# Seven-product scheme extended from the gate/up GEMMs to the FFN down projection, with accumulating DMA into the DRAM residual

A Trainium2 kernel in Tile, reviewed for correctness before it was run.

## The reference

~~~python
import math
import jax, jax.numpy as jnp
from jax import lax
import numpy as np
D_MODEL = 2048
BATCH = 1
SEQ = 256
DEPTH = 1
CHUNK = 64
NORM_EPS = 1e-6
GDN_HEADS = 8
GDN_HEAD_DIM = 128
GDN_WIDTH = GDN_HEADS * GDN_HEAD_DIM
GDN_CONV = 4
ATT_HEADS = 8
ATT_HEAD_DIM = 128
ATT_WIDTH = ATT_HEADS * ATT_HEAD_DIM
ATT_LEFT_CHUNKS = 8
BAND = (ATT_LEFT_CHUNKS + 1) * CHUNK
REL_MAX = 256
REL_SIZE = REL_MAX + CHUNK
D_FF = 5504
IN_SPLIT = (GDN_WIDTH, GDN_WIDTH, GDN_WIDTH, GDN_WIDTH, GDN_HEADS, GDN_HEADS,
            ATT_WIDTH, ATT_WIDTH, ATT_WIDTH, D_MODEL, D_MODEL)
IN_WIDTH = sum(IN_SPLIT)
kernel_name = "hybrid_gdn_chunkattn_macaron_block"
def rms_norm(x, w):
    xf = x.astype(jnp.float32)
    y = xf * lax.rsqrt(jnp.mean(xf * xf, axis=-1, keepdims=True) + NORM_EPS)
    return (y * w.astype(jnp.float32)).astype(x.dtype)
def l2_norm(x):
    return x * lax.rsqrt(jnp.sum(x * x, axis=-1, keepdims=True) + NORM_EPS)
def swiglu(h, w_gate, w_up, w_down):
    return (jax.nn.silu(h @ w_gate) * (h @ w_up)) @ w_down
def causal_depthwise_conv_silu(x, w):
    K, C = w.shape
    y = lax.conv_general_dilated(
        x, w[:, None, :].astype(x.dtype), window_strides=(1,), padding=[(K - 1, 0)],
        dimension_numbers=("NWC", "WIO", "NWC"), feature_group_count=C)
    return jax.nn.silu(y)
def gated_delta_rule(q, k, v, g, beta):
    B, H, T, Dk = k.shape
    Dv = v.shape[-1]
    n = T // CHUNK
    q = q.reshape(B, H, n, CHUNK, Dk)
    k = k.reshape(B, H, n, CHUNK, Dk)
    v = v.reshape(B, H, n, CHUNK, Dv)
    g = g.reshape(B, H, n, CHUNK)
    beta = beta.reshape(B, H, n, CHUNK)
    G = jnp.cumsum(g, axis=-1)
    causal = jnp.tril(jnp.ones((CHUNK, CHUNK), dtype=bool))
    strict = jnp.tril(jnp.ones((CHUNK, CHUNK), dtype=bool), k=-1)
    decay = jnp.exp(jnp.where(causal, G[..., :, None] - G[..., None, :], -jnp.inf))
    kb = k * beta[..., None]
    A = jnp.where(strict, jnp.einsum('bhnid,bhnjd->bhnij', kb, k) * decay, 0.0)
    eye = jnp.eye(CHUNK, dtype=A.dtype)
    IA = A + eye
    u = lax.linalg.triangular_solve(IA, v * beta[..., None], left_side=True, lower=True)
    w = lax.linalg.triangular_solve(IA, kb * jnp.exp(G)[..., None], left_side=True, lower=True)
    Aqk = jnp.where(causal, jnp.einsum('bhnid,bhnjd->bhnij', q, k) * decay, 0.0)
    qg = q * jnp.exp(G)[..., None]
    kdec = k * jnp.exp(G[..., -1:] - G)[..., None]
    chunk_decay = jnp.exp(G[..., -1])
    def step(S, inp):
        qg_c, kdec_c, u_c, w_c, aqk_c, cd_c = inp
        v_new = u_c - jnp.einsum('bhid,bhde->bhie', w_c, S)
        o_c = jnp.einsum('bhid,bhde->bhie', qg_c, S) + jnp.einsum('bhij,bhje->bhie', aqk_c, v_new)
        S = S * cd_c[..., None, None] + jnp.einsum('bhid,bhie->bhde', kdec_c, v_new)
        return S, o_c
    xs = tuple(jnp.moveaxis(a, 2, 0) for a in (qg, kdec, u, w, Aqk, chunk_decay))
    S0 = jnp.zeros((B, H, Dk, Dv), dtype=q.dtype)
    _, o = lax.scan(step, S0, xs)
    return jnp.moveaxis(o, 0, 2).reshape(B, H, T, Dv)
def gdn_branch(q, k, v, z, a, b, conv_w, A_log, dt_bias, out_norm_w):
    B, T, _ = q.shape
    qkv = causal_depthwise_conv_silu(jnp.concatenate([q, k, v], axis=-1), conv_w)
    q, k, v = jnp.split(qkv, 3, axis=-1)
    heads = lambda t: t.reshape(B, T, GDN_HEADS, GDN_HEAD_DIM).transpose(0, 2, 1, 3).astype(jnp.float32)
    qh = l2_norm(heads(q)) * (GDN_HEAD_DIM ** -0.5)
    kh = l2_norm(heads(k))
    vh = heads(v)
    g = -jnp.exp(A_log.astype(jnp.float32)) * jax.nn.softplus(a.astype(jnp.float32) + dt_bias.astype(jnp.float32))
    beta = jax.nn.sigmoid(b.astype(jnp.float32))
    o = gated_delta_rule(qh, kh, vh, g.transpose(0, 2, 1), beta.transpose(0, 2, 1))
    o = o.transpose(0, 2, 1, 3)
    zf = z.reshape(B, T, GDN_HEADS, GDN_HEAD_DIM).astype(jnp.float32)
    o = rms_norm(o, out_norm_w) * jax.nn.silu(zf)
    return o.reshape(B, T, GDN_WIDTH).astype(z.dtype)
def chunk_attention_branch(q, k, v, q_norm_w, k_norm_w, rel_bias):
    B, T, _ = q.shape
    n = T // CHUNK
    pad = ATT_LEFT_CHUNKS * CHUNK
    heads = lambda t: t.reshape(B, T, ATT_HEADS, ATT_HEAD_DIM).transpose(0, 2, 1, 3)
    qh = rms_norm(heads(q), q_norm_w).astype(jnp.float32)
    kh = rms_norm(heads(k), k_norm_w).astype(jnp.float32)
    vh = heads(v).astype(jnp.float32)
    def band(t):
        tp = jnp.pad(t, ((0, 0), (0, 0), (pad, 0), (0, 0))).reshape(B, ATT_HEADS, n + ATT_LEFT_CHUNKS, CHUNK, ATT_HEAD_DIM)
        return jnp.stack([tp[:, :, s:s + n] for s in range(ATT_LEFT_CHUNKS + 1)], axis=3).reshape(
            B, ATT_HEADS, n, BAND, ATT_HEAD_DIM)
    k_band = band(kh)
    v_band = band(vh)
    qc = qh.reshape(B, ATT_HEADS, n, CHUNK, ATT_HEAD_DIM)
    s = jnp.einsum('bhnqd,bhnkd->bhnqk', qc, k_band) * (ATT_HEAD_DIM ** -0.5)
    i = jnp.arange(CHUNK)[:, None]
    j = jnp.arange(BAND)[None, :]
    rel_idx = jnp.clip(i - j + pad, -(CHUNK - 1), REL_MAX) + (CHUNK - 1)
    bias = rel_bias.astype(jnp.float32)[:, rel_idx]
    key_pos = (jnp.arange(n)[:, None] - ATT_LEFT_CHUNKS) * CHUNK + jnp.arange(BAND)[None, :]
    valid = key_pos >= 0
    s = jnp.where(valid[:, None, :], s + bias[:, None], -jnp.inf)
    p = jax.nn.softmax(s, axis=-1)
    o = jnp.einsum('bhnqk,bhnkd->bhnqd', p, v_band).reshape(B, ATT_HEADS, T, ATT_HEAD_DIM)
    return o.transpose(0, 2, 1, 3).reshape(B, T, ATT_WIDTH).astype(q.dtype)
def setup_inputs(seed: int = 0) -> dict:
    key = jax.random.key(seed)
    ks = jax.random.split(key, 24)
    f32 = jnp.float32
    L = DEPTH
    nrm = lambda k, shape, fan_in: jax.random.normal(k, shape, f32) * (fan_in ** -0.5)
    gain = lambda k, shape: 1.0 + 0.02 * jax.random.normal(k, shape, f32)
    dt = jnp.exp(jax.random.uniform(ks[8], (L, GDN_HEADS), f32, math.log(1e-3), math.log(1e-1)))
    return {
        "x": jax.random.normal(ks[0], (BATCH, SEQ, D_MODEL), f32),
        "ffn1_norm": gain(ks[1], (L, D_MODEL)),
        "ffn1_w_gate": nrm(ks[2], (L, D_MODEL, D_FF), D_MODEL),
        "ffn1_w_up": nrm(ks[3], (L, D_MODEL, D_FF), D_MODEL),
        "ffn1_w_down": nrm(ks[4], (L, D_FF, D_MODEL), D_FF),
        "mix_norm": gain(ks[5], (L, D_MODEL)),
        "w_in": nrm(ks[6], (L, D_MODEL, IN_WIDTH), D_MODEL),
        "gdn_conv": nrm(ks[7], (L, GDN_CONV, 3 * GDN_WIDTH), GDN_CONV),
        "gdn_A_log": jnp.log(jax.random.uniform(ks[9], (L, GDN_HEADS), f32, 1.0, 16.0)),
        "gdn_dt_bias": dt + jnp.log(-jnp.expm1(-dt)),
        "gdn_out_norm": gain(ks[10], (L, GDN_HEAD_DIM)),
        "att_q_norm": gain(ks[11], (L, ATT_HEAD_DIM)),
        "att_k_norm": gain(ks[12], (L, ATT_HEAD_DIM)),
        "att_rel_bias": 0.1 * jax.random.normal(ks[13], (L, ATT_HEADS, REL_SIZE), f32),
        "w_branch_gdn": nrm(ks[14], (L, GDN_WIDTH, D_MODEL), GDN_WIDTH),
        "w_branch_att": nrm(ks[15], (L, ATT_WIDTH, D_MODEL), ATT_WIDTH),
        "w_out": nrm(ks[16], (L, D_MODEL, D_MODEL), D_MODEL),
        "ffn2_norm": gain(ks[17], (L, D_MODEL)),
        "ffn2_w_gate": nrm(ks[18], (L, D_MODEL, D_FF), D_MODEL),
        "ffn2_w_up": nrm(ks[19], (L, D_MODEL, D_FF), D_MODEL),
        "ffn2_w_down": nrm(ks[20], (L, D_FF, D_MODEL), D_FF),
    }
def reference(x, ffn1_norm, ffn1_w_gate, ffn1_w_up, ffn1_w_down, mix_norm, w_in, gdn_conv,
              gdn_A_log, gdn_dt_bias, gdn_out_norm, att_q_norm, att_k_norm, att_rel_bias,
              w_branch_gdn, w_branch_att, w_out, ffn2_norm, ffn2_w_gate, ffn2_w_up, ffn2_w_down):
    split_at = np.cumsum(IN_SPLIT)[:-1].tolist()
    for l in range(DEPTH):
        h = rms_norm(x, ffn1_norm[l])
        x = x + 0.5 * swiglu(h, ffn1_w_gate[l], ffn1_w_up[l], ffn1_w_down[l])
        h = rms_norm(x, mix_norm[l])
        proj = h @ w_in[l]
        (gq, gk, gv, gz, ga, gb, aq, ak, av, gate_gdn, gate_att) = jnp.split(proj, split_at, axis=-1)
        o_gdn = gdn_branch(gq, gk, gv, gz, ga, gb, gdn_conv[l], gdn_A_log[l], gdn_dt_bias[l], gdn_out_norm[l])
        o_att = chunk_attention_branch(aq, ak, av, att_q_norm[l], att_k_norm[l], att_rel_bias[l])
        merged = (jax.nn.sigmoid(gate_gdn) * (o_gdn @ w_branch_gdn[l])
                  + jax.nn.sigmoid(gate_att) * (o_att @ w_branch_att[l]))
        x = x + merged @ w_out[l]
        h = rms_norm(x, ffn2_norm[l])
        x = x + 0.5 * swiglu(h, ffn2_w_gate[l], ffn2_w_up[l], ffn2_w_down[l])
    return x
_drawn_inputs = setup_inputs
def setup_inputs(seed=0):
    import zlib
    import numpy as np
    out = dict(_drawn_inputs(seed))
    spreads = {}
    factors = {'ffn1_norm': 5.903,
     'mix_norm': 5.132,
     'gdn_out_norm': 8.0,
     'att_q_norm': 8.0,
     'att_k_norm': 8.0,
     'att_rel_bias': 29.238,
     'ffn2_norm': 22.304}
    for name, (base, spread) in spreads.items():
        noise = np.random.default_rng([zlib.crc32(name.encode()), seed]).standard_normal(out[name].shape)
        drawn = base * np.exp(spread * noise) if base else spread * noise
        out[name] = __import__('jax').numpy.asarray(drawn.astype(out[name].dtype))
    for name, factor in factors.items():
        out[name] = (out[name] * factor).astype(out[name].dtype)
    return out
~~~

## The kernel before

This version passed the check below.

Parts that the change does not touch are left out, as marked.

~~~python
from collections import deque
from contextlib import ExitStack
from itertools import chain
import numpy as np
import concourse.bass as bass
import concourse.tile as tile
from concourse import mybir
from concourse._compat import with_exitstack
F32 = mybir.dt.float32
F32R = mybir.dt.float32r
AF = mybir.ActivationFunctionType
ALU = mybir.AluOpType
AX = mybir.AxisListType
P = 128
T = 256
D = 2048
KD = D // P
FF = 5504
KF = FF // P
H = 8
W = H * P
EPS = 1e-6
BIG = 1e30
NB = 22
FAST = (0, 2, 5)
CHUNKS = ((0, 4), (4, 8), (8, 11))
B32 = 32
ZG = (352, 352, 336)
@with_exitstack
def block_kernel(ctx: ExitStack, tc: tile.TileContext, a: dict, out: bass.AP):
    nc = tc.nc
    PS = bass.MemoryType.PSUM
    cp = ctx.enter_context(tc.tile_pool(name="const", bufs=1))
    hp = ctx.enter_context(tc.tile_pool(name="heap", bufs=NB))
    tp = ctx.enter_context(tc.tile_pool(name="tmp", bufs=2))
    sp = ctx.enter_context(tc.tile_pool(name="small", bufs=1))
    dp = ctx.enter_context(tc.tile_pool(name="dram", bufs=1, space=bass.MemoryType.DRAM))
    accp = ctx.enter_context(tc.tile_pool(name="acc", bufs=4, space=PS))
    corep = ctx.enter_context(tc.tile_pool(name="core", bufs=4, space=PS))
    def heap(shape, dt, name):
        return hp.tile(shape, dt, tag="h", name=name)
    def acc_bank(name):
        return accp.tile([P, 512], F32, tag="acc", name=name)
    def core_bank(name):
        return corep.tile([P, 512], F32, tag="core", name=name)
    def f32(ap):
        return ap.bitcast(F32)
    vec = cp.tile([P, a["vec"].shape[1]], F32, name="vec")
    nc.sync.dma_start(vec, a["vec"])
    warm = cp.tile([P, 1], F32, name="warm")
    nc.vector.memset(warm, 0.0)
    nc.scalar.activation(warm, warm, AF.Square)
    xT = [heap([P, 8, T], F32, f"xT{b}") for b in range(2)]
    xd = [[dp.tile([P, 512], F32, name=f"xd{d}{t}") for t in range(2)] for d in range(4)]
    def load_x(k, n):
        nc.sync.dma_start(xT[k // 8][:, k % 8 : k % 8 + n, :], a["x"][:, k : k + n, :])
    cst = cp.tile([P, 6, P], F32, name="cst")
    ident, upper, lower, m_lo, m_up, ones = (cst[:, i, :] for i in range(6))
    hd = cp.tile([P, 2, H], F32, name="hd")
    vcol = lambda i: vec[:, i : i + 1]
    V_N = (0, KD, 2 * KD)
    V_CONV = 3 * KD
    V_QN, V_KN, V_ON = (V_CONV + 96 + i for i in range(3))
    def rsqrt(dst, v, n, nm):
        s = tp.tile([P, 32], F32, name=f"rs_s{nm}", tag="su", bufs=4)[:, :n]
        r = tp.tile([P, 32], F32, name=f"rs_r{nm}", tag="su", bufs=4)[:, :n]
        nc.scalar.activation(s, v, AF.Sqrt)
        nc.vector.reciprocal(r, s)
        nc.vector.tensor_mul(s, r, r)
        nc.vector.tensor_mul(s, s, v)
        nc.vector.tensor_scalar(s, s, -0.5, 1.5, op0=ALU.mult, op1=ALU.add)
        nc.vector.tensor_mul(dst, r, s)
    later = deque()
    def after(n, fn):
        later.append([n, fn])
    def tick():
        for job in later:
            job[0] -= 1
        while later and later[0][0] <= 0:
            later.popleft()[1]()
    def flush():
        while later:
            later.popleft()[1]()
    def split_to(hi, lo, src):
        nc.scalar.copy(hi, src)
        nc.vector.tensor_sub(lo, src, f32(hi))
    def turn(src, n, name):
        for c0 in range(0, n, 2):
            ps = core_bank(f"{name}_{c0}")
            m = min(2, n - c0)
            for c in range(m):
                for t in range(2):
                    nc.tensor.transpose(
                        ps[:, c * T + t * P : c * T + (t + 1) * P], src(t)[:, (c0 + c) * P : (c0 + c + 1) * P], ident
                    )
            yield c0, m, ps[:, : m * T].rearrange("p (c t) -> p c t", c=m)
    class Xr:
        def __init__(self, nm, wi, fast=()):
            self.nm, self.wi, self.fast = nm, wi, fast
            self.blk, self.half = {}, None
            self.acc = sp.tile([P, 2, 4], F32, name=f"ssq{nm}", tag="ssq", bufs=2)
            self.rn = sp.tile([P, 2], F32, name=f"rn{nm}", tag="rn", bufs=2)
        def place(self, j):
            if j in self.fast:
                self.blk[j] = heap([P, 2, 8, P], F32R, f"xf{self.nm}_{j}")
            elif self.half is None:
                self.half = heap([P, 2, 2, 4, P], F32R, f"xr{self.nm}_{j}")
                self.blk[j] = self.half[:, 0]
            else:
                self.blk[j], self.half = self.half[:, 1], None
            return self.blk[j]
        def w(self, j, i):
            return vcol(V_N[self.wi] + 2 * j + i)
        def plain(self, j, src):
            b = self.place(j)
            for i in range(2):
                hi, lo = (b[:, s, 2 * i : 2 * i + 2, :].rearrange("p t x -> p (t x)") for s in range(2))
                nc.scalar.activation(hi, src(i), AF.Copy, scale=self.w(j, i))
                nc.vector.scalar_tensor_tensor(lo, src(i), self.w(j, i), f32(hi), op0=ALU.mult, op1=ALU.subtract)
        def sums(self, a, s):
            nc.vector.tensor_add(s[:, 0], a[:, 1], a[:, 3])
            nc.vector.tensor_sub(s[:, 1], s[:, 0], a[:, 0])
            nc.vector.tensor_sub(s[:, 2], a[:, 0], a[:, 1])
            nc.vector.tensor_sub(s[:, 3], a[:, 2], s[:, 1])
        def scale(self, j, src, a):
            for i in range(2):
                nc.scalar.activation(
                    a[:, 2 * i : 2 * i + 2, :].rearrange("p t x -> p (t x)"), src(i), AF.Copy, scale=self.w(j, i)
                )
        def more(self, j, src, blocks=slice(4, 8)):
            a, s = (wide(f"x{x}{self.nm}{j}").rearrange("p (b x) -> p b x", x=P) for x in "as")
            self.scale(j, src, a)
            self.sums(a, s)
            for b, v in ((0, a), (4, s)):
                if b >= blocks.start:
                    split_to(self.blk[j][:, 0, b : b + 4], self.blk[j][:, 1, b : b + 4], v)
        def add(self, j, src):
            if j in self.fast:
                self.place(j)
                self.more(j, src, slice(0, 8))
            else:
                self.plain(j, src)
        def turn(self, g, xs):
            for c0, m, ps in turn(lambda t: xs[t], 4, f"xt{self.nm}{g}"):
                self.add(2 * g + c0 // 2, lambda i: ps[:, i, :])
        def square(self, g, xs):
            for t in range(2):
                sq = wide(f"sq{self.nm}_{g}{t}")
                nc.scalar.activation(sq, xs[t], AF.Square, accum_out=self.acc[:, t, g : g + 1])
        def finish(self):
            v = sp.tile([P, 2], F32, name=f"nv{self.nm}", tag="nv", bufs=2)
            nc.vector.reduce_sum(v, self.acc, axis=AX.X)
            nc.vector.tensor_scalar(v, v, 1.0 / D, EPS, op0=ALU.mult, op1=ALU.add)
            rsqrt(self.rn, v, 2, f"n{self.nm}")
        def sums_of(self, j, i):
            return [self.blk[j][:, s, i] for s in range(2)]
        def st(self, k, t):
            return self.sums_of(k // 2, 2 * (k % 2) + t)
    def quads(blk):
        return lambda k, t: [blk[k // 4][:, k % 4, s, t * P : (t + 1) * P] for s in range(2)]
    def t_pieces(src, c0, nt, k0, k1):
        for k in range(k0, k1, 2):
            e = min(k + 2, k1)
            yield src[c0 : c0 + nt, :, k * P : e * P].rearrange("c p x -> p c x"), nt, e - k
    def n_pieces(src, n, kt):
        per = 1024 // n
        for k in range(0, kt, per):
            e = min(k + per, kt)
            yield src[:, k * n : e * n], n, e - k
    FG = [(c, min(4, KF - c)) for c in range(0, KF, 4)]
    def fast_pairs(f, i):
        return () if f == "1" and i == 0 else FAST
    def plan():
        for f in "12":
            for a0, a1 in CHUNKS:
                for i in range(a0, a1):
                    c, m = FG[i]
                    for j, gu in enumerate(zip(*(t_pieces(a[w + f], c, m, 0, KD) for w in ("wg", "wu")))):
                        yield j in fast_pairs(f, i), gu
                for d in range(4):
                    yield from twos(t_pieces(a["wd" + f], 4 * d, 4, FG[a0][0], sum(FG[a1 - 1])))
            if f == "2":
                return
            yield from twos(mixing())
    def twos(pieces):
        for p in pieces:
            yield False, (p, next(pieces))
    def mixing():
        c0 = 0
        for n in ZG:
            yield from n_pieces(a["wv"][:, c0 * KD : (c0 + n) * KD], n, KD)
            c0 += n
        for g in range(4):
            yield from n_pieces(a["wa"][g], 512, KD)
        for c in range(0, 24, 4):
            yield from t_pieces(a["wc"], c, 4, 0, KD)
        for d in range(4):
            yield from t_pieces(a["wbr"], KD + 4 * d, 4, 0, H)
        for d in range(4):
            yield from t_pieces(a["wgt"], KD + 4 * d, 4, 0, KD)
        for g in (4, 5):
            yield from n_pieces(a["wa"][g], 512, KD)
        for d in range(4):
            yield from t_pieces(a["wgt"], 4 * d, 4, 0, KD)
        for d in range(4):
            yield from t_pieces(a["wbr"], 4 * d, 4, 0, H)
        for d in range(4):
            yield from t_pieces(a["wo"], 4 * d, 4, 0, KD)
    weights = enumerate(plan())
    loaded, ready = deque(), deque()
    PREP, LOAD = 5, 2
    def load():
        i, (fast, pieces) = next(weights, (None, (None, None)))
        if pieces is None:
            return
        raw = heap([P, 2, 1024], F32, f"raw{i}")
        for at, (src, n, kk) in enumerate(pieces):
            if len(src.shape) == 3:
                nc.sync.dma_start(raw[:, at, : n * kk * P].rearrange("p (c x) -> p c x", c=n), src)
            else:
                nc.sync.dma_start(raw[:, at, : n * kk], src)
        loaded.append((i, fast, pieces, raw))
    def begin():
        while len(loaded) < 1 + LOAD and len(loaded) < left[0]:
            load()
        left[0] -= 1
        i, fast, pieces, raw = loaded.popleft()
        if not fast:
            out = []
            ms = [n * kk * (P if len(src.shape) == 3 else 1) for src, n, kk in pieces]
            cuts = [(slice(0, 2), ms[0])] if ms[0] == ms[1] else [(slice(at, at + 1), m) for at, m in enumerate(ms)]
            hl = [heap([P, 2, 1024], F32R, f"w{x}{i}") for x in "hl"]
            todo = [tuple(w[:, at, :m] for w in (*hl, raw)) for at, m in cuts]
            for hi, _, src in todo:
                nc.scalar.copy(hi, src)
            for at, (src, n, kk) in enumerate(pieces):
                if len(src.shape) == 3:
                    n *= P
                    cols = [w[:, at, : ms[at]].rearrange("p (c k x) -> p c k x", k=kk, x=P) for w in hl]
                    cols = [[w[:, :, j, :] for j in range(kk)] for w in cols]
                else:
                    cols = [[w[:, at, j * n : (j + 1) * n] for j in range(kk)] for w in hl]
                out.append((1, (*cols, n)))
            begun.append((todo, out))
            return
        n = pieces[0][1] * P
        s = heap([P, 4, n], F32, f"s{i}")
        w1 = heap([P, 2, 2 * n], F32R, f"w{i}")
        w2 = heap([P, 2, n], F32R, f"v{i}")
        R = raw[:, :, : 2 * n].rearrange("p b (c k x) -> p b c k x", k=2, x=P)
        S = s.rearrange("p b (c x) -> p b c x", x=P)
        nc.vector.tensor_sub(S[:, 0:2], R[:, 1].rearrange("p c k x -> p k c x"), R[:, :, :, 0])
        nc.vector.tensor_add(S[:, 2], S[:, 1], R[:, 0, :, 0])
        nc.vector.tensor_sub(S[:, 3], R[:, 0, :, 1], S[:, 2])
        col = lambda w: w.rearrange("p (c x) -> p c x", x=P)
        parts = [(w1[:, 0], w1[:, 1], raw[:, 0, : 2 * n]), (col(w2[:, 0]), col(w2[:, 1]), R[:, 1, :, 1])]
        for hi, lo, src in parts:
            nc.scalar.copy(hi, src)
        sh, sl = (heap([P, 4, n], F32R, f"s{x}{i}") for x in "hl")
        nc.scalar.copy(sh, s)
        parts.append((sh, sl, s))
        k = w1.rearrange("p s (c k x) -> p s c k x", k=2, x=P)
        w11, w21 = ([k[:, s, :, b, :] for s in range(2)] for b in range(2))
        t1, t3, t2, t4 = ((sh[:, b], sl[:, b]) for b in range(4))
        w22 = (w2[:, 0], w2[:, 1])
        prods = ((1, 0, w11), (2, 2, w21), (6, 5, t2), (7, 6, t3), (4, 3, t4), (5, 4, t1), (3, 7, w22))
        begun.append((parts, [(4, prods)]))
    begun = deque()
    taken = [0]
    def prepare():
        if not begun or (taken[0] and left[0]):
            begin()
        if len(begun) == 1 and taken[0] and left[0]:
            begin()
        todo, out = begun.popleft()
        for hi, lo, src in todo:
            nc.vector.tensor_sub(lo, src, f32(hi))
        ready.extend(out)
    left = [sum(1 for _ in plan())]
    def take_weights():
        tick()
        while sum(c for c, _ in ready) <= min(PREP, taken[0]) and (left[0] or begun):
            prepare()
        taken[0] += 1
        return ready.popleft()[1]
    def run(gen):
        for _ in gen:
            pass
    def weave(core, fill):
        for n in core:
            for _ in range(n):
                next(fill, None)
    def product(dst, act, wt, start, stop):
        (ah, al), (wh, wl) = act, wt
        dst = dst[:, : int(np.prod(wh.shape[1:]))]
        if len(wh.shape) == 3:
            dst = dst.rearrange("p (c x) -> p c x", x=P)
        nc.tensor.matmul(dst, ah, wh, start=start, stop=False)
        nc.tensor.matmul(dst, ah, wl, start=False, stop=False)
        nc.tensor.matmul(dst, al, wh, start=False, stop=stop)
    def gemm(pss, kt, st, n):
        run(gemm_steps(pss, kt, st, n))
    def gemm_steps(pss, kt, st, n):
        k = 0
        while k < kt:
            wh, wl, m = take_weights()
            assert m == n, (m, n)
            for w in zip(wh, wl):
                for t in range(2):
                    product(pss[t], st(k, t), w, k == 0, k == kt - 1)
                k += 1
            if k < kt:
                yield
    def pair(name):
        return [acc_bank(f"{name}{t}") for t in range(2)]
    def wide(name, n=512):
        return tp.tile([P, 512], F32, name=name, tag="w", bufs=8)[:, :n]
    def gate_up(nm, f, i, xr, jobs, feed):
        c, m = FG[i]
        n, fast = m * P, fast_pairs(f, i)
        size = {b: len(fast) for b in range(1, 9)}
        for b in (2, 3, 4, 8):
            size[b] += 2 * (KD // 2 - len(fast))
        size[8] -= len(fast)
        done = dict.fromkeys(size, 0)
        banks = {}
        def add(b, act, wt):
            if b not in banks:
                banks[b] = (acc_bank if b < 5 else core_bank)(f"pf{nm}_{c}_{b}")[:, :n]
            done[b] += 1
            product(banks[b], act, wt, done[b] == 1, done[b] == size[b])
        ev = {}
        idle = 0
        for j in range(KD // 2):
            if j in fast:
                ps = take_weights()
                for at, (b, i7, w) in enumerate(ps):
                    add(b, xr.sums_of(j, i7), w)
                    if at == 3:
                        tick()
            else:
                for s in range(2):
                    wh, wl, _ = take_weights()
                    if feed and s == 0:
                        feed(j)
                    for k, w in enumerate(zip(wh, wl)):
                        for t in range(2):
                            add((2, 4, 3, 8)[2 * s + t], xr.st(2 * j + k, t), w)
                    idle += 1
                    if idle > 3 and jobs:
                        jobs.popleft()()
            if fast and j == fast[-1]:
                idle = 1
                g0, u0, g1, u1 = (wide(f"e{nm}_{c}_{x}", n) for x in range(4))
                nc.scalar.copy(g0, banks[1])
                nc.vector.tensor_add(u0, banks[6], g0)
                nc.vector.tensor_add(g1, banks[7], u0)
                nc.vector.tensor_add(u1, banks[5], g1)
                nc.vector.tensor_add(u0, banks[5], u0)
                ev = {2: g0, 3: u0, 4: g1, 8: u1}
        if i == 0:
            xr.finish()
        gs = [ev.get(b) if fast else wide(f"g{nm}_{c}{b}", n) for b in (2, 4)]
        us = [ev.get(b) if fast else wide(f"u{nm}_{c}{b}", n) for b in (3, 8)]
        src = dict(banks)
        if fast:
            for b in (2, 3, 4, 8):
                nc.vector.tensor_add(ev[b], banks[b], ev[b])
            src = ev
        for t in range(2):
            sc = xr.rn[:, t : t + 1]
            nc.scalar.activation(gs[t], src[(2, 4)[t]], AF.Silu, scale=sc)
        for t in range(2):
            sc = xr.rn[:, t : t + 1]
            nc.vector.scalar_tensor_tensor(us[t], src[(3, 8)[t]], sc, gs[t], op0=ALU.mult, op1=ALU.mult)
        return us
    def ffn(nm, xr, nxt, feed=None):
        f = "1" if feed else "2"
        jobs = deque()
        def hidden(hb, us, m, c0):
            for c, mm, ps in turn(lambda t: us[t][:, c0 * P :], min(2, m - c0), f"{hb.name}_{c0}"):
                dst = hb[:, c0 : c0 + mm]
                split_to(dst[:, :, 0, :], dst[:, :, 1, :], ps)
        for a0, a1 in CHUNKS:
            hid = []
            for i in range(a0, a1):
                m = FG[i][1]
                us = gate_up(nm, f, i, xr, jobs, feed if i == 0 else None)
                hb = heap([P, 4, 2, T], F32R, f"hid{nm}_{i}")
                hid.append(hb)
                for c0 in range(0, m, 2):
                    jobs.append(lambda hb=hb, us=us, m=m, c0=c0: hidden(hb, us, m, c0))
            n = 3
            while jobs:
                after(n, jobs.popleft())
                n += 1
            last = a1 == len(FG)
            for d in range(4):
                pd = pair(f"pd{nm}_{a0}{d}")
                xs = fetch(d, f"{nm}{a0}")
                gemm(pd, sum(FG[a1 - 1]) - FG[a0][0], quads(hid), 512)
                for t in range(2):
                    nc.vector.scalar_tensor_tensor(xs[t], pd[t], 0.5, xs[t], op0=ALU.mult, op1=ALU.add)
                if not last:
                    put(xs, d)
                elif nxt:
                    norm(nxt, d, xs)
                elif d < 3:
                    after(3, lambda d=d, xs=xs: store(d, xs))
                else:
                    store(d, xs)
    def fetch(d, nm):
        xs = [wide(f"x{nm}_{d}{t}") for t in range(2)]
        for t in range(2):
            nc.sync.dma_start(xs[t], xd[d][t])
        return xs
    def put(xs, d):
        for t in range(2):
            nc.sync.dma_start(xd[d][t], xs[t])
    def norm(nxt, d, xs):
        put(xs, d)
        nxt.square(d, xs)
        after(3, lambda: nxt.turn(d, xs))
    def store(d, xs):
        for c0, m, ps in turn(lambda t: xs[t], 4, f"yt{d}"):
            y = wide(f"y{d}{c0}").rearrange("p (c t) -> p c t", c=m)
            if c0:
                nc.vector.tensor_copy(y, ps)
            else:
                nc.scalar.copy(y, ps)
            nc.sync.dma_start(out[:, 4 * d + c0 : 4 * d + c0 + m, :], y)
    def attention_project(xr, ab):
        nat = {nm: heap([P, 2, H, P], F32, f"att_{nm}") for nm in "qkv"}
        flat = nat["v"].rearrange("p t h d -> p t (h d)")
        c0 = 0
        for g, n in enumerate(ZG):
            pss = pair(f"pav{g}")
            gemm(pss, KD, xr.st, n)
            if g == 0:
                xr.finish()
            m = min(n, W - c0)
            for t in range(2):
                sc = xr.rn[:, t : t + 1]
                nc.scalar.activation(flat[:, t, c0 : c0 + m], pss[t][:, :m], AF.Copy, scale=sc)
                if m < n:
                    nc.scalar.activation(
                        ab[:, :, t, :], pss[t][:, m:n].rearrange("p (i h) -> p i h", i=2), AF.Copy, scale=sc
                    )
            c0 += n
        for i, nm in enumerate("qk"):
            for g in range(2):
                pss = pair(f"pa{nm}{g}")
                gemm(pss, KD, xr.st, 512)
                for t in range(2):
                    nc.scalar.activation(
                        nat[nm][:, t, 4 * g : 4 * g + 4, :], pss[t].rearrange("p (h d) -> p h d", h=4),
                        AF.Copy, scale=xr.rn[:, t : t + 1],
                    )
        return nat
    def attention(nat, ob):
        bias = heap([P, 2, H, P], F32, "att_bias")
        nc.sync.dma_start(bias, a["bias"])
        nc.vector.memset(bias[0:64, 0, :, 64:128], -BIG)
        ss = sp.tile([P, 2, 2, H], F32, name="att_ss")
        for i, nm in enumerate("qk"):
            sqb = heap([P, 2, H, P], F32, f"asq{nm}")
            for t in range(2):
# ... lines 468 to 471 left out
        v = sp.tile([P, 2, 2, H], F32, name="att_v")
        nc.vector.tensor_scalar(v, ss, 1.0 / P, EPS, op0=ALU.mult, op1=ALU.add)
        r = sp.tile([P, 2, 2, H], F32, name="att_r")
        flat = lambda t: t.rearrange("p i t h -> p (i t h)")
        rsqrt(flat(r), flat(v), 32, "att")
        nc.vector.tensor_scalar_mul(r[:, 0], r[:, 0], P**-0.5)
        qk = sp.tile([P, 1], F32, name="att_qk")
        nc.vector.tensor_mul(qk, vcol(V_QN), vcol(V_KN))
        tr = {}
        yield 3
        for i, nm in enumerate("qk"):
            for t in range(2):
                nc.vector.tensor_mul(
# ... lines 485 to 488 left out
            for t in range(2):
                for g in range(2):
                    ps = core_bank(f"atr{nm}{t}{g}")
                    for j in range(4):
                        nc.tensor.transpose(ps[:, j * P : (j + 1) * P], nat[nm][:, t, 4 * g + j, :], ident)
                    dst = tr[nm][:, 4 * g : 4 * g + 4, t * P : (t + 1) * P]
                    src = ps.rearrange("p (h d) -> p h d", h=4)
                    if nm == "q":
                        nc.vector.tensor_scalar_mul(dst, src, qk)
                    else:
                        nc.scalar.copy(dst, src)
                    yield 1
        qT, kT, vn = tr["q"], tr["k"], nat["v"]
# ... lines 502 to 504 left out
        def scores(i, t, h0):
            hn, nk = 4 // (t + 1), (t + 1) * P
            psv = core_bank(f"as{i}").rearrange("p (h k) -> p h k", h=hn)
            for j in range(hn):
                nc.tensor.matmul(
# ... lines 510 to 515 left out
            mx = sp.tile([P, hn], F32, name=f"mx{i}", tag="mx", bufs=3)
            nc.vector.tensor_reduce(mx, s, axis=AX.X, op=ALU.max, negate=True)
            den = sp.tile([P, hn], F32, name=f"den{i}", tag="den", bufs=3)
# ... lines 519 to 521 left out
        def turn(i, t, h0):
# ... lines 523 to 525 left out
            for j in range(hn):
                nc.vector.tensor_scalar_mul(s[:, j, :], s[:, j, :], den[:, j : j + 1])
            pt = core_bank(f"apt{i}")
            for j in range(4):
                nc.tensor.transpose(pt[:, j * P : (j + 1) * P], scr[:, i % 2, j * P : (j + 1) * P], ident)
            nc.scalar.copy(scr[:, 2 + i % 2], pt)
        def values(i, t, h0):
            hn = 4 // (t + 1)
            pT = scr[:, 2 + i % 2].rearrange("p (h a k) -> p h a k", h=hn, k=P)
            po = core_bank(f"ao{i}")
            for j in range(hn):
                for b in range(t + 1):
# ... lines 538 to 540 left out
            dst = ob[h0 // 4][:, h0 % 4 : h0 % 4 + hn, :, t * P : (t + 1) * P]
            split_to(dst[:, :, 0, :], dst[:, :, 1, :], po[:, 0 : hn * P].rearrange("p (h k) -> p h k", h=hn))
        n = len(groups)
        for i in range(n + 2):
            for lag, stage in enumerate((scores, turn, values)):
                if 0 <= i - lag < n:
                    stage(i - lag, *groups[i - lag])
            yield 3
    def gdn_project(xr, blk):
        def convolve(i, hh, s):
            b = blk["qkv"[i]]
            for c0, m, ps in turn(lambda t: s[t], 4, f"ct{i}{hh}"):
                for c in range(m):
                    h = 4 * hh + c0 + c
                    y = b[:, h, :]
                    cw = lambda j: vcol(V_CONV + 4 * (8 * i + h) + j)
                    nc.scalar.activation(y, ps[:, c, :], AF.Copy, scale=cw(3))
                    for j in range(1, 4):
                        nc.vector.scalar_tensor_tensor(
                            y[:, j:], ps[:, c, : T - j], cw(3 - j), y[:, j:], op0=ALU.mult, op1=ALU.add
                        )
            y = b[:, 4 * hh : 4 * hh + 4, :]
            nc.scalar.activation(y, y, AF.Silu)
        for i, nm in enumerate("qkv"):
            blk[nm] = heap([P, H, T], F32, f"gdn_{nm}")
            for hh in range(2):
                pss = pair(f"pc{i}{hh}")
                yield from gemm_steps(pss, KD, xr.st, 512)
                s = [wide(f"c{i}{hh}{t}") for t in range(2)]
                for t in range(2):
                    nc.scalar.activation(s[t], pss[t], AF.Copy, scale=xr.rn[:, t : t + 1])
                after(3, lambda i=i, hh=hh, s=s: convolve(i, hh, s))
                yield
    def small(nm):
        return sp.tile([P, 2, H], F32, name=f"gs_{nm}")
    def gdn_decay(ab, dec):
        u = small("u")
        for t in range(2):
            nc.vector.tensor_add(u[:, t], ab[:, 0, t], hd[:, 1])
        e, den, s1, s2, pl = (small(n) for n in ("e", "den", "s1", "s2", "pl"))
        nc.scalar.activation(e, u, AF.Abs)
        nc.scalar.activation(e, e, AF.Exp, scale=-1.0)
        nc.vector.tensor_scalar_add(den, e, 2.0)
        nc.vector.reciprocal(den, den)
        nc.vector.tensor_mul(s1, e, den)
        nc.vector.tensor_mul(s2, s1, s1)
        nc.vector.tensor_scalar(pl, s2, 2.0 / 17, 2.0 / 15, op0=ALU.mult, op1=ALU.add)
        for c in (13, 11, 9, 7, 5, 3, 1):
            nc.vector.tensor_mul(pl, pl, s2)
# ... lines 590 to 593 left out
        al = sp.tile([P, H], F32, name="gs_al")
        nc.scalar.activation(al, hd[:, 0], AF.Exp)
        g = small("g")
        for t in range(2):
            nc.vector.scalar_tensor_tensor(g[:, t], u[:, t], -1.0, al, op0=ALU.mult, op1=ALU.mult)
        beta = small("beta")
        nc.scalar.activation(beta, ab[:, 1], AF.Exp, scale=-1.0)
        nc.vector.tensor_scalar_add(beta, beta, 1.0)
        nc.vector.reciprocal(beta, beta)
        pG = core_bank("pG")
        for t in range(2):
            nc.tensor.matmul(pG[:, t * H : (t + 1) * H], upper, g[:, t], start=True, stop=True)
        nc.tensor.matmul(pG[:, 2 * H : 3 * H], lower, g[:, 0], start=True, stop=True)
        G = small("G")
        nc.vector.tensor_copy(G.rearrange("p t h -> p (t h)"), pG[:, 0 : 2 * H])
        eL = sp.tile([P, H], F32, name="gs_eL")
# ... lines 610 to 612 left out
        yield 2
        pT = core_bank("pGT")
        nc.tensor.transpose(pT[0:16, 0:P], G.rearrange("p t h -> p (t h)"), ident)
        GT = sp.tile([16, P], F32, name="gdn_GT")
        nc.vector.tensor_copy(GT, pT[0:16, 0:P])
        gd = dp.tile([16, P], F32, name="gdn_G")
        nc.sync.dma_start(gd, GT)
        dec.update(beta=beta, G=G, eG=eG, eL=eL, gd=gd)
    def gdn_core(blk, dec, res):
        QT, KT, VT = blk["q"], blk["k"], blk["v"]
# ... lines 623 to 626 left out
        ss = sp.tile([P, 2, 2, H], F32, name="gdn_ss")
        kd = sp.tile([P, H, P], F32, name="gdn_kd")
        sqb = heap([P, 4, 4, P], F32, "gdn_sq")
        for i, src in enumerate((KT, QT)):
            for t in range(2):
                for hh in range(2):
                    ps = core_bank(f"psq{i}{t}{hh}")
                    for j in range(4):
                        nc.tensor.transpose(ps[:, j * P : (j + 1) * P], src[:, 4 * hh + j, t * P : (t + 1) * P], ident)
                    if i == 0 and t == 0:
                        for j in range(4):
                            h = 4 * hh + j
                            nc.scalar.activation(kd[:, h], ps[:, j * P : (j + 1) * P], AF.Copy, scale=eL[:, h : h + 1])
                    sq = sqb[:, 2 * t + hh]
                    nc.scalar.activation(sq, ps.rearrange("p (h d) -> p h d", h=4), AF.Square)
                    nc.vector.reduce_sum(ss[:, i, t, 4 * hh : 4 * hh + 4], sq, axis=AX.X)
                    yield (t + hh) % 2
        qe = small("qe")
        nc.vector.tensor_scalar(qe, ss[:, 1], EPS, P * EPS, op0=ALU.add, op1=ALU.mult)
        kv = small("kv")
        nc.vector.tensor_scalar_add(kv, ss[:, 0], EPS)
# ... lines 648 to 650 left out
        nc.vector.tensor_mul(brk, beta, rk)
        nc.vector.scalar_tensor_tensor(nbr2, brk, -1.0, rk, op0=ALU.mult, op1=ALU.mult)
        nc.vector.tensor_mul(nbg, nbr2, eG)
        E1 = heap([P, 2, H, P], F32, "gdn_E1")
# ... lines 655 to 664 left out
        for t in range(2):
            nc.scalar.activation(E1[:, t], E1[:, t], AF.Exp, scale=-1.0)
            nc.scalar.activation(E2[:, t], E2[:, t], AF.Exp)
        tk = lambda B, h, t: B[:, h, t * P : (t + 1) * P]
        grp = lambda ps: ps.rearrange("p (h d) -> p h d", h=4)
        units = lambda B: B.rearrange("p t h d -> p (t h) d")
        lw = heap([P, 2, B32 * B32], F32, "gdn_lw")
        ls = heap([P, 4, 512], F32, "gdn_ls")
        Xl = ls[:, 0].rearrange("p (c i) -> p c i", i=B32)
        nc.sync.dma_start(Xl, a["xid"])
        halves = lambda n: [(slice(b, b + n), slice(b + n, b + 2 * n)) for b in range(0, P, 2 * n)]
        strips = [slice(b, b + B32) for b in range(0, P, B32)]
        for t in range(2):
            for hh in range(2):
                ps = core_bank(f"pkk{t}{hh}")
                for j in range(4):
                    h = 4 * hh + j
                    nc.tensor.matmul(ps[:, j * P : (j + 1) * P], tk(KT, h, t), tk(KT, h, t), start=True, stop=True)
                for j in range(4):
                    h = 4 * hh + j
                    nc.vector.scalar_tensor_tensor(
                        E1[:, t, h], ps[:, j * P : (j + 1) * P], nbr2[:, t, h : h + 1], E1[:, t, h],
                        op0=ALU.mult, op1=ALU.mult,
                    )
                yield 1
        A = units(E1)
        Dp = lw[:, 0].rearrange("p (j a u) -> p j a u", a=2, u=2 * H)
        L = lw[:, 1].rearrange("p (j i) -> p j i", i=B32)
        for n, b in enumerate(strips):
            src = A[b, :, b].rearrange("p u j -> p j u").unsqueeze(2).to_broadcast([B32, B32, 2, 2 * H])
            if n % 2:
                nc.vector.tensor_copy(Dp[b], src)
            else:
                nc.scalar.copy(Dp[b], src)
        yield 3
        nc.vector.transpose(lw[:, 1], lw[:, 0])
# ... lines 701 to 709 left out
        Tt = heap([P, 2 * H, P], F32, "gdn_T")
        nc.gpsimd.memset(Tt, 0.0)
        tiles = (slice(0, H), slice(H, 2 * H))
        pk = {}
        for n in (32, 64):
            pk[n] = heap([P, 2, H, P], F32, f"gdn_pk{n}")
            nc.gpsimd.memset(pk[n], 0.0)
            for lo, hi in halves(n):
                nc.gpsimd.tensor_copy(pk[n][hi, 0, :, lo], A[hi, tiles[0], lo])
                nc.gpsimd.tensor_copy(pk[n][lo, 0, :, hi], A[hi, tiles[1], lo])
        nc.vector.transpose(ls[:, 1], ls[:, 0])
        yield 1
        def block(b, us):
            return ls[b, 1].rearrange("p (c a u) -> p u a c", a=2, u=2 * H)[:, us]
        R = ls[:, 2].rearrange("p (u c) -> p u c", c=64)
        Q = ls[:, 3].rearrange("p (u c) -> p u c", c=64)
        for lo, hi in halves(32):
            nc.vector.transpose(R[hi, :, 0:32], block(hi, tiles[0]))
            nc.vector.transpose(R[lo, :, 0:32], block(hi, tiles[1]))
            for at, us in ((lo, tiles[0]), (hi, tiles[1])):
                nc.scalar.copy(pk[32][at, 1, :, at].rearrange("p u (a c) -> p u a c", a=2), block(lo, us))
# ... lines 731 to 771 left out
        S = QT[:, :, 0:P]
# ... lines 773 to 827 left out
        res[:] = o, ro
    def z_project(xr, res):
        z = heap([P, 2, H, P], F32, "gdn_z")
        for g in range(2):
# ... lines 832 to 877 left out
    xr1.plain(0, pair_of_x(0))
    def feed(s):
        if s < 7:
            xr1.plain(s + 1, pair_of_x(s + 1))
# ... lines 882 to 896 left out
    ab = sp.tile([P, 2, 2, H], F32, name="gdn_ab")
# ... lines 898 to 958 left out
_ORDER = ["x", "vec", "cst", "xid", "hd", "bias", "wg1", "wu1", "wd1", "wa", "wv", "wc", "wgt", "wbr", "wo", "wg2", "wu2", "wd2"]
# ... lines 960 to 1013 left out
def kernel(**inputs):
# ... lines 1015 to 1019 left out
    for name in _ORDER:
        args[name] = nc.dram_tensor(name, m[name].shape, mybir.dt.from_np(m[name].dtype), kind="ExternalInput").ap()
    out = nc.dram_tensor("y", (P, KD, T), F32, kind="ExternalOutput").ap()
# ... lines 1023 to 1028 left out
~~~

## The change

The seven-product (Winograd-style) block scheme already used for gate/up is factored into `seven` and applied to three of the eight K pairs (`DOWN`) in the down projection, for the two chunks whose K is 16 tiles. `hidden` now also builds the four activation sums for those pairs straight from the transposed PSUM bank. The factor 0.5 moves into the hidden activations through `half_rn`. The fast chunks then add their result to the residual in DRAM with a GpSimd accumulating DMA instead of fetch, add and put.

~~~diff
--- before.py
+++ after.py
@@ -22,8 +22,9 @@
 EPS = 1e-6
 BIG = 1e30
 NB = 22
 FAST = (0, 2, 5)
+DOWN = (2, 4, 6)
 CHUNKS = ((0, 4), (4, 8), (8, 11))
 B32 = 32
 ZG = (352, 352, 336)
 @with_exitstack
@@ -93,14 +94,21 @@
                     nc.tensor.transpose(
                         ps[:, c * T + t * P : c * T + (t + 1) * P], src(t)[:, (c0 + c) * P : (c0 + c + 1) * P], ident
                     )
             yield c0, m, ps[:, : m * T].rearrange("p (c t) -> p c t", c=m)
+    def act_sums(a, s):
+        a0, a1, b0, b1 = a
+        nc.vector.tensor_add(s[:, 0], a1, b1)
+        nc.vector.tensor_sub(s[:, 1], s[:, 0], a0)
+        nc.vector.tensor_sub(s[:, 2], a0, a1)
+        nc.vector.tensor_sub(s[:, 3], b0, s[:, 1])
     class Xr:
         def __init__(self, nm, wi, fast=()):
             self.nm, self.wi, self.fast = nm, wi, fast
             self.blk, self.half = {}, None
             self.acc = sp.tile([P, 2, 4], F32, name=f"ssq{nm}", tag="ssq", bufs=2)
             self.rn = sp.tile([P, 2], F32, name=f"rn{nm}", tag="rn", bufs=2)
+            self.half_rn = sp.tile([P, 2], F32, name=f"rh{nm}", tag="rh", bufs=2)
         def place(self, j):
             if j in self.fast:
                 self.blk[j] = heap([P, 2, 8, P], F32R, f"xf{self.nm}_{j}")
             elif self.half is None:
@@ -116,22 +124,17 @@
             for i in range(2):
                 hi, lo = (b[:, s, 2 * i : 2 * i + 2, :].rearrange("p t x -> p (t x)") for s in range(2))
                 nc.scalar.activation(hi, src(i), AF.Copy, scale=self.w(j, i))
                 nc.vector.scalar_tensor_tensor(lo, src(i), self.w(j, i), f32(hi), op0=ALU.mult, op1=ALU.subtract)
-        def sums(self, a, s):
-            nc.vector.tensor_add(s[:, 0], a[:, 1], a[:, 3])
-            nc.vector.tensor_sub(s[:, 1], s[:, 0], a[:, 0])
-            nc.vector.tensor_sub(s[:, 2], a[:, 0], a[:, 1])
-            nc.vector.tensor_sub(s[:, 3], a[:, 2], s[:, 1])
         def scale(self, j, src, a):
             for i in range(2):
                 nc.scalar.activation(
                     a[:, 2 * i : 2 * i + 2, :].rearrange("p t x -> p (t x)"), src(i), AF.Copy, scale=self.w(j, i)
                 )
         def more(self, j, src, blocks=slice(4, 8)):
             a, s = (wide(f"x{x}{self.nm}{j}").rearrange("p (b x) -> p b x", x=P) for x in "as")
             self.scale(j, src, a)
-            self.sums(a, s)
+            act_sums([a[:, b] for b in range(4)], s)
             for b, v in ((0, a), (4, s)):
                 if b >= blocks.start:
                     split_to(self.blk[j][:, 0, b : b + 4], self.blk[j][:, 1, b : b + 4], v)
         def add(self, j, src):
@@ -169,17 +172,26 @@
             yield src[:, k * n : e * n], n, e - k
     FG = [(c, min(4, KF - c)) for c in range(0, KF, 4)]
     def fast_pairs(f, i):
         return () if f == "1" and i == 0 else FAST
+    def down_pairs(a0, a1):
+        return DOWN if sum(FG[a1 - 1]) - FG[a0][0] == 16 else ()
     def plan():
         for f in "12":
             for a0, a1 in CHUNKS:
                 for i in range(a0, a1):
                     c, m = FG[i]
                     for j, gu in enumerate(zip(*(t_pieces(a[w + f], c, m, 0, KD) for w in ("wg", "wu")))):
                         yield j in fast_pairs(f, i), gu
-                for d in range(4):
-                    yield from twos(t_pieces(a["wd" + f], 4 * d, 4, FG[a0][0], sum(FG[a1 - 1])))
+                k0, k1 = FG[a0][0], sum(FG[a1 - 1])
+                cols = lambda d: t_pieces(a["wd" + f], 4 * d, 4, k0, k1)
+                if down_pairs(a0, a1):
+                    for d in (0, 2):
+                        for j, ab in enumerate(zip(cols(d), cols(d + 1))):
+                            yield j in down_pairs(a0, a1), ab
+                else:
+                    for d in range(4):
+                        yield from twos(cols(d))
             if f == "2":
                 return
             yield from twos(mixing())
     def twos(pieces):
@@ -314,29 +326,27 @@
     def pair(name):
         return [acc_bank(f"{name}{t}") for t in range(2)]
     def wide(name, n=512):
         return tp.tile([P, 512], F32, name=name, tag="w", bufs=8)[:, :n]
-    def gate_up(nm, f, i, xr, jobs, feed):
-        c, m = FG[i]
-        n, fast = m * P, fast_pairs(f, i)
+    def seven(nm, n, fast, act, jobs=(), feed=None):
         size = {b: len(fast) for b in range(1, 9)}
         for b in (2, 3, 4, 8):
             size[b] += 2 * (KD // 2 - len(fast))
         size[8] -= len(fast)
         done = dict.fromkeys(size, 0)
         banks = {}
         def add(b, act, wt):
             if b not in banks:
-                banks[b] = (acc_bank if b < 5 else core_bank)(f"pf{nm}_{c}_{b}")[:, :n]
+                banks[b] = (acc_bank if b < 5 else core_bank)(f"p{nm}_{b}")[:, :n]
             done[b] += 1
             product(banks[b], act, wt, done[b] == 1, done[b] == size[b])
         ev = {}
         idle = 0
         for j in range(KD // 2):
             if j in fast:
                 ps = take_weights()
                 for at, (b, i7, w) in enumerate(ps):
-                    add(b, xr.sums_of(j, i7), w)
+                    add(b, act(j, i7), w)
                     if at == 3:
                         tick()
             else:
                 for s in range(2):
@@ -344,64 +354,87 @@
                     if feed and s == 0:
                         feed(j)
                     for k, w in enumerate(zip(wh, wl)):
                         for t in range(2):
-                            add((2, 4, 3, 8)[2 * s + t], xr.st(2 * j + k, t), w)
+                            add((2, 4, 3, 8)[2 * s + t], act(j, 2 * k + t), w)
                     idle += 1
                     if idle > 3 and jobs:
                         jobs.popleft()()
             if fast and j == fast[-1]:
                 idle = 1
-                g0, u0, g1, u1 = (wide(f"e{nm}_{c}_{x}", n) for x in range(4))
+                g0, u0, g1, u1 = (wide(f"e{nm}_{x}", n) for x in range(4))
                 nc.scalar.copy(g0, banks[1])
                 nc.vector.tensor_add(u0, banks[6], g0)
                 nc.vector.tensor_add(g1, banks[7], u0)
                 nc.vector.tensor_add(u1, banks[5], g1)
                 nc.vector.tensor_add(u0, banks[5], u0)
                 ev = {2: g0, 3: u0, 4: g1, 8: u1}
+        if not fast:
+            return banks
+        for b in (2, 3, 4, 8):
+            nc.vector.tensor_add(ev[b], banks[b], ev[b])
+        return ev
+    def gate_up(nm, f, i, xr, jobs, feed):
+        c, m = FG[i]
+        n, fast = m * P, fast_pairs(f, i)
+        src = seven(f"f{nm}_{c}", n, fast, xr.sums_of, jobs, feed)
         if i == 0:
             xr.finish()
-        gs = [ev.get(b) if fast else wide(f"g{nm}_{c}{b}", n) for b in (2, 4)]
-        us = [ev.get(b) if fast else wide(f"u{nm}_{c}{b}", n) for b in (3, 8)]
-        src = dict(banks)
-        if fast:
-            for b in (2, 3, 4, 8):
-                nc.vector.tensor_add(ev[b], banks[b], ev[b])
-            src = ev
-        for t in range(2):
-            sc = xr.rn[:, t : t + 1]
-            nc.scalar.activation(gs[t], src[(2, 4)[t]], AF.Silu, scale=sc)
-        for t in range(2):
-            sc = xr.rn[:, t : t + 1]
-            nc.vector.scalar_tensor_tensor(us[t], src[(3, 8)[t]], sc, gs[t], op0=ALU.mult, op1=ALU.mult)
+            nc.vector.tensor_scalar_mul(xr.half_rn, xr.rn, 0.5)
+        gs = [src[b] if fast else wide(f"g{nm}_{c}{b}", n) for b in (2, 4)]
+        us = [src[b] if fast else wide(f"u{nm}_{c}{b}", n) for b in (3, 8)]
+        for t in range(2):
+            nc.scalar.activation(gs[t], src[(2, 4)[t]], AF.Silu, scale=xr.rn[:, t : t + 1])
+        for t in range(2):
+            nc.vector.scalar_tensor_tensor(
+                us[t], src[(3, 8)[t]], xr.half_rn[:, t : t + 1], gs[t], op0=ALU.mult, op1=ALU.mult
+            )
         return us
     def ffn(nm, xr, nxt, feed=None):
         f = "1" if feed else "2"
         jobs = deque()
-        def hidden(hb, us, m, c0):
+        def hidden(hb, us, m, c0, more):
             for c, mm, ps in turn(lambda t: us[t][:, c0 * P :], min(2, m - c0), f"{hb.name}_{c0}"):
                 dst = hb[:, c0 : c0 + mm]
                 split_to(dst[:, :, 0, :], dst[:, :, 1, :], ps)
+                if more is not None:
+                    s = wide(f"s{hb.name}_{c0}").rearrange("p (b x) -> p b x", x=P)
+                    b = ps.rearrange("p c (t x) -> p (c t) x", x=P)
+                    nc.scalar.copy(s[:, 2], b[:, 1])
+                    act_sums([b[:, 0], s[:, 2], b[:, 2], b[:, 3]], s)
+                    split_to(more[:, 0], more[:, 1], s)
         for a0, a1 in CHUNKS:
-            hid = []
+            hid, fast, sums, half = [], down_pairs(a0, a1), {}, None
             for i in range(a0, a1):
                 m = FG[i][1]
                 us = gate_up(nm, f, i, xr, jobs, feed if i == 0 else None)
                 hb = heap([P, 4, 2, T], F32R, f"hid{nm}_{i}")
                 hid.append(hb)
                 for c0 in range(0, m, 2):
-                    jobs.append(lambda hb=hb, us=us, m=m, c0=c0: hidden(hb, us, m, c0))
+                    j = 2 * (i - a0) + c0 // 2
+                    if j in fast:
+                        half = heap([P, 2, 2, 4, P], F32R, f"hs{nm}_{i}{j}") if half is None else half
+                        sums[j], half = (half[:, 0], half) if len(sums) % 2 == 0 else (half[:, 1], None)
+                    jobs.append(lambda hb=hb, us=us, m=m, c0=c0, s=sums.get(j): hidden(hb, us, m, c0, s))
             n = 3
             while jobs:
                 after(n, jobs.popleft())
                 n += 1
             last = a1 == len(FG)
+            act = quads(hid)
+            if fast:
+                block = lambda j, b: act(2 * j + b // 2, b % 2) if b < 4 else [sums[j][:, s, b - 4] for s in range(2)]
+                for d in (0, 2):
+                    ev = seven(f"d{nm}_{a0}{d}", 512, fast, block)
+                    for b, (dd, t) in {2: (0, 0), 3: (1, 0), 4: (0, 1), 8: (1, 1)}.items():
+                        nc.gpsimd.dma_start(xd[d + dd][t], ev[b], accum_op=ALU.add)
+                continue
             for d in range(4):
                 pd = pair(f"pd{nm}_{a0}{d}")
                 xs = fetch(d, f"{nm}{a0}")
-                gemm(pd, sum(FG[a1 - 1]) - FG[a0][0], quads(hid), 512)
+                gemm(pd, sum(FG[a1 - 1]) - FG[a0][0], act, 512)
                 for t in range(2):
-                    nc.vector.scalar_tensor_tensor(xs[t], pd[t], 0.5, xs[t], op0=ALU.mult, op1=ALU.add)
+                    nc.vector.tensor_add(xs[t], xs[t], pd[t])
                 if not last:
                     put(xs, d)
                 elif nxt:
                     norm(nxt, d, xs)
~~~

## The check

The check is the build for the chip, then a run in the instruction-level simulator with its race detector on. The run must end, and the outputs must be finite and agree with the reference within bounds. The ways it can end:

A. it passes
B. a data race: two accesses to the same memory (SBUF, PSUM or DRAM) that nothing orders, a PSUM bank conflict among them
C. a semaphore race: a wait that different increments can meet, or an increment or clear that is not ordered with a wait and can change what the wait sees
D. deadlock or hang: instructions wait on each other for ever, whether the build finds the cycle, the simulator stops, or the run times out
E. NaN or inf turns up in an output or on the way
F. wrong values: finite, but they differ from the reference by more than the check allows
G. a read of memory that was never written or still holds another tile's data, or an access out of bounds
H. the build refuses the kernel: no space, an operand or instruction that the hardware rules do not allow, or a check of the builder such as low-precision accumulation
I. the chip stops the program with an error

## The review, before the run

**Algebra and indices: safe.**
- `act_sums` reproduces the old `sums`, with a0, a1, b0, b1 as blocks 0 to 3.
- In `hidden`, "p c (t x) -> p (c t) x" gives block 2c+t. This matches `act(2 * j + b // 2, b % 2)`.
- Non-fast banks (2,4,3,8) at `2*s+t` match the output map `{2: (0,0), 3: (1,0), 4: (0,1), 8: (1,1)}`.
- `plan` zips columns d and d+1, and `seven` takes them in that order.
- Group sizes hold: banks 1, 5, 6, 7 get 3 products; 2, 3, 4 get 13; 8 gets 10.
- The 0.5 is applied once, through `half_rn`, which is written at i == 0. The plain down path drops its own 0.5.

**Operand rules: safe.** Each vector op in `hidden` has one PSUM input, because block 1 is first copied to `s[:, 2]`. Accumulation is issued from GpSimd, as the Trainium skill's DMA page requires.

**DRAM `xd`: safe.** Accumulates, later fetches and the initial stores touch the same tiles in program order, so Tile orders them.

**Late hidden jobs in the down phase: safe.** `after(3)` and `after(4)` fire during j=1. Blocks 6 and 7 are first read at j=6 and j=7. Only bank 8 holds a core slot by then.

**Heap: tight.** Held throughout the down phase are xr 6 + hid 4 + hs 2 = 12. An N item begun ahead holds raw and wh (2). Two loaded raws add 2, a new fast item holds raw, s, w1, w2, sh (5), and wl adds 1. That makes 22 = NB. It fits with no slack, because ready weights can drain.

**PSUM core banks against the `w` tag: the least trusted place.** Consider `gate_up` for i=2 of the first chunk, with FAST=(0,2,5).

1. At j=0, products open core banks 6, 7 and 5. At j=1, s=1, bank 8 is opened. All four `core` slots are taken.
2. `idle` is 2 after j=1, 3 after j=3 s=0 and 4 after j=3 s=1. `if idle > 3 and jobs` pops a job there, before the `ev` block at j=5.
3. That job is `hidden` for i=1, c0=0, so j = 2*1+0 = 2, which is in `DOWN`. `more` is not None.
4. Its `turn` asks for a fifth core bank. Nothing is free until bank 5, 6, 7 or 8 is released.
5. Banks 5, 6 and 7 are released only by `nc.vector.tensor_add(u0, banks[6], g0)` and the lines after it. They write `u0, g1, u1`, which, like `g0`, are `wide` tiles. Bank 8 is released later still, by an add into u1.
6. The new `s = wide(...)` in `hidden` has the same tag "w". Its first write, `nc.scalar.copy(s[:, 2], b[:, 1])`, comes earlier in the code than `nc.scalar.copy(g0, banks[1])`.

Tiles of one tag are first written in code order, so g0 waits for s. s waits for the transposed bank, that bank waits for bank 6, and bank 6 waits for u0 and g0. This is a cycle. The eight `w` buffers do not help, since order and not count blocks g0.

The old `hidden` also asked for the fifth bank at this point, but it wrote only heap tiles. The F5 weights were already prepared at that time: N3b + N4 + F5 = 1+2+4 in `ready`. The j=5 products and the evacuation could therefore overtake the transposes. The added `w` tile removes that escape. The same happens at i=3 with j=4.

**Other items: safe.** The mixing Xr's `half_rn` is never touched. `half` packing gives j=2 and j=4 one tile and j=6 another.

Chances: A 12%, B 2%, C 1%, D 76%, E 1%, F 3%, G 2%, H 3%, I 0%.
Forecast: D.

## The result

The version deadlocked.

~~~text
DeadlockException: Deadlock detected!
Tile hid1_1_881_0_0_1021 (needed by I-1022, InstMatmult from kernel.py::94) is waiting for a slot of tag 'core' of pool 'core' (bufs=4); all of that tag's slots are held by pf1_8_5_903, pf1_8_6_891, pf1_8_7_895, pf1_8_8_942.
If the tiles on a line above must be live at the same time, raise bufs= for their tag or give some of them another tag.
  line 1056, in kernel: with tile.TileContext(nc) as tc:
~~~

## The repair

A later version passed the same check. Against the failing version:

~~~diff
--- before.py
+++ after.py
@@ -15,19 +15,19 @@
 T = 256
 D = 2048
 KD = D // P
 FF = 5504
 KF = FF // P
 H = 8
 W = H * P
 EPS = 1e-6
 BIG = 1e30
-NB = 22
+NB = 23
 FAST = (0, 2, 5)
 DOWN = (2, 4, 6)
 CHUNKS = ((0, 4), (4, 8), (8, 11))
 B32 = 32
 ZG = (352, 352, 336)
 @with_exitstack
 def block_kernel(ctx: ExitStack, tc: tile.TileContext, a: dict, out: bass.AP):
     nc = tc.nc
     PS = bass.MemoryType.PSUM
@@ -351,19 +351,19 @@
             else:
                 for s in range(2):
                     wh, wl, _ = take_weights()
                     if feed and s == 0:
                         feed(j)
                     for k, w in enumerate(zip(wh, wl)):
                         for t in range(2):
                             add((2, 4, 3, 8)[2 * s + t], act(j, 2 * k + t), w)
                     idle += 1
-                    if idle > 3 and jobs:
+                    if idle > 3 and jobs and j > max(fast, default=-1):
                         jobs.popleft()()
             if fast and j == fast[-1]:
                 idle = 1
                 g0, u0, g1, u1 = (wide(f"e{nm}_{x}", n) for x in range(4))
                 nc.scalar.copy(g0, banks[1])
                 nc.vector.tensor_add(u0, banks[6], g0)
                 nc.vector.tensor_add(g1, banks[7], u0)
                 nc.vector.tensor_add(u1, banks[5], g1)
                 nc.vector.tensor_add(u0, banks[5], u0)
@@ -652,19 +652,19 @@
         nc.sync.dma_start(gd, GT)
         dec.update(beta=beta, G=G, eG=eG, eL=eL, gd=gd)
     def gdn_core(blk, dec, res):
         QT, KT, VT = blk["q"], blk["k"], blk["v"]
         beta, G, eG, eL, gd = (dec[n] for n in ("beta", "G", "eG", "eL", "gd"))
         Gb = heap([P, 2, H, P], F32, "gdn_Gb")
         nc.sync.dma_start(Gb.rearrange("p t h j -> p (t h) j"), gd.partition_broadcast(P))
         yield 1
         ss = sp.tile([P, 2, 2, H], F32, name="gdn_ss")
-        kd = sp.tile([P, H, P], F32, name="gdn_kd")
+        kd = heap([P, H, P], F32, "gdn_kd")
         sqb = heap([P, 4, 4, P], F32, "gdn_sq")
         for i, src in enumerate((KT, QT)):
             for t in range(2):
                 for hh in range(2):
                     ps = core_bank(f"psq{i}{t}{hh}")
                     for j in range(4):
                         nc.tensor.transpose(ps[:, j * P : (j + 1) * P], src[:, 4 * hh + j, t * P : (t + 1) * P], ident)
                     if i == 0 and t == 0:
                         for j in range(4):
~~~

## Which parts matter

Each of these was run through the same check:

- only the part of the repair at lines 24 to 24 (from `NB = 22`) of the failing version: was refused by the build ("ValueError: Not enough space for pool "small" with 6.78125 kb per partition, max_allocated=0 in MemoryType.SB. There was 3.65625 kb per partition left /   Pool allocated at kernel.py:37 /   line 1057, in kernel: block_kernel(tc, args, out)")
- only the part of the repair at lines 360 to 360 (from `if idle > 3 and jobs:`) of the failing version: passed the check
- only the part of the repair at lines 661 to 661 (from `kd = sp.tile([P, H, P], F32, name="gdn_kd")`) of the failing version: deadlocked, as before

## Why

**Who holds and who waits.** The waiter's name decodes to `hidden` for i=1, c0=0. The holders `pf1_8_…` are banks 5, 6, 7 and 8 of `gate_up` with c=8, which is i=2 of the first chunk.

**Code order in that `gate_up`, with FAST = (0, 2, 5):**
1. j=0 opens core banks 6, 7 and 5. j=1, s=1 opens bank 8. All four `core` slots are now taken.
2. `idle` is 2 after j=1, 3 after j=3 s=0, and 4 after j=3 s=1. There `if idle > 3 and jobs:` pops the first job, `hidden` for i=1, c0=0. Its `turn` asks for a fifth core bank.
3. This job has j = 2·1+0 = 2, which is in `DOWN`, so `more` is set. After the transposes and a `split_to` into `hb`, it makes the first write to `s = wide(...)`, tag "w", by `nc.scalar.copy(s[:, 2], b[:, 1])`.
4. Only at j=5 does the evacuation block follow. It first writes `g0, u0, g1, u1`, also tag "w".
5. Bank 8 is read after j=7, by an add into `ev[8]`.

The holders therefore come first in code, then the waiter, then the reads that would release the holders.

**The cycle.** The transposes wait for a core slot. Banks 5, 6 and 7 are freed by the adds into u0, g1 and u1, and bank 8 later still. Those tiles share a tag with `s`, and tiles of one tag are first written in code order, so they follow `s`. `s` is written from the transposes' bank, so none of these can move.

The kernel before also asked for a fifth bank at this point and passed. Apart from the transposed bank, its `hidden` wrote only heap tiles, and F5's weights had been prepared earlier in code. The j=5 products and the evacuation could therefore be taken ahead of the transposes. The new "w" tile closes that way out. The jobs popped during i=1 have j=0 and j=1, which are not in `DOWN`, so the stall first appears at i=2.

**The repair.** The line `if idle > 3 and jobs and j > max(fast, default=-1):` alone passed. It holds every job popped inside `seven` back until after the last fast pair. `idle` is reset to 1 at j=5, so the pops fall at j=7, s=0 and s=1. By then g0 to u1 are written earlier in code than `s`, and banks 5, 6 and 7 have readers ahead of the transposes. Only bank 8 still holds a core slot. This removes the circular demand and does not merely silence the check.

**Lines the pass does not need.** The move of `kd` alone deadlocked as before. `NB = 23` alone was refused for space. A heap slot is 2·1024·4 bytes = 8 KiB per partition, and the build had 3.65625 kb left for a pool needing 6.78125. `kd` takes 8·128·4 bytes = 4 KiB, so moving it to the heap leaves 2.78125 to place. The two changes look like one memory rearrangement; the pair without the `idle` line was not run, and the `idle` line passes without either.

The message's advice to raise `bufs=` for `core` has no room. `acc` and `core` take 4 + 4 banks, and the Trainium skill's PSUM page gives eight.

**Not settled.** The tool message names only the `core` tag. The link through "w" comes from the code, the slot order and the pass of the earlier version. Giving `s` a tag of its own while keeping the early pops was not run.

## On a chip

No harm on a chip: the exception is raised while the kernel is built, at `with tile.TileContext(nc) as tc:`, so no program results that a chip could run. This rests on the tool message alone.

## The review in hindsight

The review was right in letter and place, and the evidence fits its mechanism: gate_up i=2, the job with j=2, and banks 5, 6, 7 and 8. The tool message names exactly that waiter and those holders.

The deciding step was not counting the fifth bank, since the earlier version asked for it too and passed. It was asking what the new `hidden` writes before the evacuation can run: "The new `s = wide(...)` in `hidden` has the same tag "w"", placed in code order against `nc.scalar.copy(g0, banks[1])`. The review also explained why the old code escaped, which ties the fault to the change.

One count is slightly off. "N3b + N4 + F5 = 1+2+4 in `ready`" is the state before N3b is taken. At the pop, N3b is gone and 2+4 remain. F5 is prepared either way, so the conclusion stands.

Its finding that the heap fits NB = 22 is borne out by the run that passed with the `idle` line alone; that run does not show whether there is slack.

## What to carry to other kernels

When a deferred job gains a temporary tile, find every place where the job can be popped and list which slots of each tag are held there. Then compare the first write of the new tile with the first writes, in the same tag, of the tiles needed to release what is held; a free buffer does not help if code order puts the blocked tile first. A request for one bank too many can pass as long as the releasing work can be taken ahead of it, and one shared tag can end that. Where it does, move the pop behind the evacuation in code.
